# A change to a kernel

A Trainium2 kernel in raw Bass. Each change is traced through the code before it is run; then its result is given, and at the end why.

## The inputs

From the reference program:

~~~python
D_MODEL = 1024
BATCH = 1
SEQ = 1024
DEPTH = 1
DEC_BATCH = 8
DEC_SEQ = 4
PAST_LEN = 2048
PAGE_SIZE = 128
N_HEADS = 8
N_KV_HEADS = 2
HEAD_DIM = 64
Q_GROUP = N_HEADS // N_KV_HEADS
WINDOW = 128
ATTN_WIDTH = N_HEADS * HEAD_DIM
KV_WIDTH = N_KV_HEADS * HEAD_DIM
SGU_GROUPS = 4
SGU_WIDTH = D_MODEL // 2
SGU_GROUP_DIM = SGU_WIDTH // SGU_GROUPS
CHUNK = 128
N_GROUPS = 4
EXPERTS_PER_GROUP = 4
N_EXPERTS = N_GROUPS * EXPERTS_PER_GROUP
TOP_K = 2
D_EXPERT = 256
D_IN = ATTN_WIDTH + 2 * KV_WIDTH + 2 * SGU_WIDTH + 2 * D_MODEL
EPS = 1e-6
NEG_INF = -1e30
kernel_name = "hybrid_swa_sink_sgu_hmoe_step"
_drawn_inputs = setup_inputs
def setup_inputs(seed: int = 0) -> dict:
    key = jax.random.key(seed)
    ks = jax.random.split(key, 26)
    def nrm(k, shape, scale):
        return jax.random.normal(k, shape, jnp.float32) * scale
    cache_shape = (DEPTH, DEC_BATCH, WINDOW, N_KV_HEADS, HEAD_DIM)
    return {
        "x_prompt": nrm(ks[0], (BATCH, SEQ, D_MODEL), 1.0),
        "x_sample": nrm(ks[1], (DEC_BATCH, DEC_SEQ, D_MODEL), 1.0),
        "cache_k_win": nrm(ks[2], cache_shape, 1.0),
        "cache_v_win": nrm(ks[3], cache_shape, 1.0),
        "norm1_g": 1.0 + nrm(ks[4], (DEPTH, D_MODEL), 0.02),
        "w_in": nrm(ks[5], (DEPTH, D_MODEL, D_IN), D_MODEL ** -0.5),
        "q_norm_g": 1.0 + nrm(ks[6], (DEPTH, HEAD_DIM), 0.02),
        "k_norm_g": 1.0 + nrm(ks[7], (DEPTH, HEAD_DIM), 0.02),
        "attn_sinks": nrm(ks[8], (DEPTH, N_HEADS), 0.5),
        "ln_v_g": 1.0 + nrm(ks[9], (DEPTH, SGU_WIDTH), 0.02),
        "ln_v_b": nrm(ks[10], (DEPTH, SGU_WIDTH), 0.02),
        "w_spatial": nrm(ks[11], (DEPTH, SGU_GROUPS, CHUNK, CHUNK), 0.5 * CHUNK ** -0.5),
        "b_spatial": 1.0 + nrm(ks[12], (DEPTH, SGU_GROUPS, CHUNK), 0.1),
        "w_branch_a": nrm(ks[13], (DEPTH, ATTN_WIDTH, D_MODEL), ATTN_WIDTH ** -0.5),
        "w_branch_b": nrm(ks[14], (DEPTH, SGU_WIDTH, D_MODEL), SGU_WIDTH ** -0.5),
        "w_out": nrm(ks[15], (DEPTH, D_MODEL, D_MODEL), D_MODEL ** -0.5),
        "norm2_g": 1.0 + nrm(ks[16], (DEPTH, D_MODEL), 0.02),
        "w_router_group": nrm(ks[17], (DEPTH, D_MODEL, N_GROUPS), D_MODEL ** -0.5),
        "b_router_group": nrm(ks[18], (DEPTH, N_GROUPS), 0.01),
        "w_router_expert": nrm(ks[19], (DEPTH, D_MODEL, N_EXPERTS), D_MODEL ** -0.5),
        "b_router_expert": nrm(ks[20], (DEPTH, N_EXPERTS), 0.01),
        "w_exp_gate": nrm(ks[21], (DEPTH, N_EXPERTS, D_MODEL, D_EXPERT), D_MODEL ** -0.5),
        "w_exp_up": nrm(ks[22], (DEPTH, N_EXPERTS, D_MODEL, D_EXPERT), D_MODEL ** -0.5),
        "w_exp_down": nrm(ks[23], (DEPTH, N_EXPERTS, D_EXPERT, D_MODEL), D_EXPERT ** -0.5),
    }
def setup_inputs(seed=0):
    import zlib
    import numpy as np
    out = dict(_drawn_inputs(seed))
    spreads = {}
    factors = {'q_norm_g': 7.52,
     'k_norm_g': 2.701,
     'attn_sinks': 64.0,
     'ln_v_g': 24.016,
     'ln_v_b': 22.647,
     'b_router_group': 3.91,
     'b_router_expert': 12.592,
     'norm2_g': 3.42}
    for name, (base, spread) in spreads.items():
        noise = np.random.default_rng([zlib.crc32(name.encode()), seed]).standard_normal(out[name].shape)
        drawn = base * np.exp(spread * noise) if base else spread * noise
        out[name] = __import__('jax').numpy.asarray(drawn.astype(out[name].dtype))
    for name, factor in factors.items():
        out[name] = (out[name] * factor).astype(out[name].dtype)
    return out
~~~

## The kernel

This version passes the check below. Parts that the changes do not touch are left out, as marked.

~~~python
import itertools
import math
from contextlib import ExitStack
import concourse.bass as bass
from concourse import mybir
F32 = mybir.dt.float32
F32R = mybir.dt.float32r
I32 = mybir.dt.int32
ALU = mybir.AluOpType
ACT = mybir.ActivationFunctionType
AX_X = mybir.AxisListType.X
P = 128
D = 1024
KD = D // P
SEQ = 1024
DEC_B, DEC_T = 8, 4
NS = DEC_B * DEC_T
NTOK = SEQ + NS
PT = SEQ // P
NT = PT + 1
# ... lines 21 to 26 left out
SG = 4
# ... lines 28 to 33 left out
TC = NTOK // 3
EARLY = ((0,), (1,), ())
LATE = sum(len(ks) for ks in EARLY)
NG, EPG = 4, 4
NE = NG * EPG
NR = NG + NE
# ... lines 40 to 43 left out
MOST_STEPS = (2 * NTOK + NE * (SLOT - 1)) // SLOT
MOST_STEPS += MOST_STEPS % 2
# ... lines 46 to 51 stand in the diff
DMA = 16
def rows(t):
    return P if t < PT else NS
def toks(t):
    return slice(t * P, t * P + rows(t))
# ... lines 57 to 62 left out
        mm = eng.matmul(out, ll, rh, start=False, stop=last and k == nk - 1)
# ... lines 64 to 66 left out
def bank(psum, n):
    return psum[:, n, :]
# ... lines 69 to 74 left out
        self.eng, self.sem, self.n = eng, sem, 0
    def did(self, ins):
        self.n += 1
        ins.then_inc(self.sem, 1)
        self.eng.wait_ge(self.sem, self.n)
class Flow:
    def __init__(self, sem, start=2):
        self.sem, self.start = sem, start
# ... lines 83 to 86 left out
    def wait(self, eng, n):
        eng.wait_ge(self.sem, self.after(n))
# ... lines 89 to 91 left out
def attention_phase(nc, io, keep, psum):
    ident, hT, oaT = keep["ident"], (keep["hT_hi"], keep["hT_lo"]), (keep["oaT_hi"], keep["oaT_lo"])
    SK = WIN + NS
    with ExitStack() as ctx:
        def sb(name, shape, dt=F32):
            return ctx.enter_context(nc.sbuf_tensor(name, shape, dt))
# ... lines 98 to 100 left out
        def sem(name):
            keep["used"].append(keep["early_semaphores"].enter_context(nc.semaphore("a_" + name)))
            return keep["used"][-1]
# ... lines 104 to 106 left out
        _, pT_spread = brief((("ahead_of_pT", [P, SG * NTOK + 2 * KD * P]), ("pT_spread", [P, SPREAD])))
        keep["mixT"] = mixT = keep["mixing"].enter_context(nc.sbuf_tensor("mixT", [P, SG, NTOK], F32))
# ... lines 109 to 162 left out
        w_mixT_s = keep["lg"][0:NS, :, :].rearrange("p t n -> p (t n)")[:, 0:SG * NS].rearrange("p (h n) -> p h n", h=SG)
# ... lines 164 to 169 left out
        act_step, dve_step, pool_step = sem("act_step"), sem("dve_step"), sem("pool_step")
# ... lines 171 to 193 left out
        v_const_in, zeroed, blocks_in = sem("v_const_in"), sem("v_zeroed"), sem("v_blocks_in")
# ... lines 195 to 216 left out
        def _(sp):
            def load_x(t):
# ... lines 219 to 222 left out
                sp.dma_start(x_rows[0:rows(t), :], io["x"][toks(t), :]).then_inc(x_came, DMA)
            def load_xT(t):
# ... lines 225 to 228 left out
                sp.dma_start(xT_tile[t % 2][:, :, 0:rows(t)], io["xT"][:, :, toks(t)]).then_inc(xT_came[t % 2], DMA)
# ... lines 230 to 266 left out
            sp.wait_ge(zeroed, 1)
# ... lines 268 to 284 left out
            sp.dma_start(io["new_vs"].rearrange("a b t g c -> (a b t) (g c)"), vs[0:NS, PT % 2, :]).then_inc(vs_stored, DMA)
            sp.wait_ge(vs_stored, DMA)
        @block.gpsimd
        def _(pool):
# ... lines 289 to 303 left out
            def h_low(t):
                for half in range(2):
                    pool.wait_ge(h_hi_made, 2 * t + half + 1)
                    ks = slice(4 * half, 4 * half + 4)
                    pool.tensor_tensor(hT[1][:, ks, toks(t)], h_raw[:, half, :, 0:rows(t)],
                                       hT[0][:, ks, toks(t)].bitcast(F32), ALU.subtract).then_inc(h_lo_made, 1)
# ... lines 310 to 347 left out
            pool.memset(w_mixT_s[:, :, :], 0.0).then_inc(zeroed, 1)
# ... lines 349 to 354 left out
            for t in range(NT):
# ... lines 356 to 360 left out
                if t == PT - 1:
                    pool.wait_ge(vs_made, t)
                    pool.wait_ge(zeroed, 1)
                    pool.wait_ge(blocks_in, DMA * DEC_B)
                    pool.affine_select(out=w_mixT_s[:, :, :], in_=w_mixT_s[:, :, :], compare_op=ALU.is_ge, fill=0.0, base=0,
                                       pattern=[[0, SG], [1, NS]], channel_multiplier=-1).then_inc(mix_ready, 1)
# ... lines 367 to 377 left out
        def _(act):
# ... lines 379 to 383 left out
            def first_normalise():
                act.wait_ge(x_rstd, 1)
                act.activation(x_norm[:, :], x_rows, ACT.Copy, scale=xrs[:, 0:1]).then_inc(x_normed, 1)
            def diagonal(t):
# ... lines 388 to 392 left out
                act.activation(diag[0:n, 0:n], ident[0:n, 0:n], ACT.Copy, scale=xrs[0:n, t:t + 1]).then_inc(diag_made, 1)
            def h_high(t):
                for half in range(2):
                    act.wait_ge(h_scaled, 2 * t + half + 1)
                    act.activation(hT[0][:, 4 * half:4 * half + 4, toks(t)], h_raw[:, half, :, 0:rows(t)],
                                   ACT.Copy).then_inc(h_hi_made, 1)
            def copy_q(t):
# ... lines 400 to 403 left out
                act.activation(z[0:n, 0:AW], bank(psum, 0)[0:n, 0:AW], ACT.Copy).then_inc(z_copied, 1)
# ... lines 405 to 408 left out
            def copy_kv(t):
# ... lines 410 to 413 left out
                act.activation(z[0:n, AW:], bank(psum, 1)[0:n, 0:KVW], ACT.Copy).then_inc(act_step, 1)
                if t >= 4:
                    act.wait_ge(o_made, 2 * (t - 2))
                act.activation(v_ring[0:n, t % 4, :], bank(psum, 1)[0:n, KVW:2 * KVW], ACT.Copy).then_inc(z_copied, 1)
                act.wait_ge(act_step, t + 1)
                act.activation(z_sq[0:n, AW:], z[0:n, AW:], ACT.Square).then_inc(z_squared, 1)
            def copy_qT(t):
# ... lines 421 to 426 left out
                if t < PT:
                    for gp in range(2):
                        gs = slice(2 * gp, 2 * gp + 2)
                        act.activation(qT[:, gs, :], src[:, gs, :], ACT.Copy, scale=qk_gain[:, 0:1]).then_inc(qT_copied, 1)
# ... lines 431 to 443 left out
            def copy_rT(t):
# ... lines 445 to 447 left out
                act.activation(rT, bank(psum, 0), ACT.Copy).then_inc(rT_copied, 1)
            def oa_high(t):
# ... lines 450 to 455 left out
                act.activation(oaT[0][:, :, toks(t)], src.rearrange("p (k c) -> p k c", k=KE)[:, :, 0:rows(t)],
                               ACT.Copy).then_inc(oa_hi_made, 1)
            square(0)
            first_normalise()
            for n, c in enumerate(W_ORDER):
                act.wait_ge(w_in[c], DMA)
                act.activation(w_hi[:, :, c * P:(c + 1) * P], raw[c], ACT.Copy).then_inc(w_hi_made, 1)
# ... lines 463 to 467 left out
            def vs_high(c):
                act.wait_ge(vs_in[c], DMA)
                act.wait_ge(q_made, NT)
                act.activation(w_hi[:, :, c * P:(c + 1) * P], vs_raw[c], ACT.Copy).then_inc(vs_hi_made, 1)
# ... lines 472 to 523 left out
            act.activation(first_u[1][:, :, :], first_u[0][:, :, :], ACT.Copy).then_inc(first_hi_made, 1)
# ... lines 525 to 529 left out
        def _(pe):
# ... lines 531 to 589 left out
            def qk_turn(t):
# ... lines 591 to 599 left out
                pe.transpose(bank(psum, 1)[:, KT_AT:KT_AT + n], k_norm[0:n, :, :].rearrange("p k d -> p (k d)"),
                             ident[0:n, 0:n]).then_inc(qkT_made, 1)
# ... lines 602 to 769 left out
            product(pe, u_bank(psum, 0)[:, 0:TC], lambda k: (first_u[1][:, k, :], first_u[2][:, k, :]),
                    lambda k: (hT[0][:, k, 0:TC], hT[1][:, k, 0:TC]), KD).then_inc(first_made, 1)
# ... lines 772 to 774 left out
        def _(dve):
# ... lines 776 to 781 left out
            def first_h_scale():
                dve.wait_ge(first_turned, 1)
                for half in range(2):
                    ks = slice(4 * half, 4 * half + 4)
                    dve.tensor_tensor(h_raw[:, half, :, :], bank(psum, 6 + half).rearrange("p (k c) -> p k c", k=4),
                                      g1[:, ks].unsqueeze(2).broadcast_to([P, 4, P]), ALU.mult).then_inc(h_scaled, 1)
# ... lines 788 to 807 left out
            def k_scale(t):
# ... lines 809 to 812 left out
                dve.tensor_tensor(k_norm[0:n, :, :], z[0:n, AW:].rearrange("p (k d) -> p k d", d=HD),
                                  qkr[0:n, HEADS:].unsqueeze(2).broadcast_to([n, KV, HD]), ALU.mult).then_inc(k_normed, 1)
                if t == PT:
                    dve.wait_ge(k_out_stored, DMA)
                if t >= PT - 1:
                    dve.wait_ge(k_normed, t + 1)
                    dve.tensor_tensor(k_out[0:n, :, :], k_norm[0:n, :, :],
                                      k_gain[0:n, :].unsqueeze(1).broadcast_to([n, KV, HD]), ALU.mult).then_inc(k_out_made, 1)
# ... lines 821 to 854 left out
            def invert_dens(t):
# ... lines 856 to 861 left out
                dve.tensor_copy(o_sb[:, :, :, :].rearrange("p g k d -> p (g k) d"),
                                rden[:, :, :].rearrange("p a n -> p (a n)").unsqueeze(2).broadcast_to([P, HEADS, HD])).then_inc(rd_made, 1)
# ... lines 864 to 867 left out
            def oa_low(t):
                dve.wait_ge(oa_hi_made, t + 1)
                src = o_n if t < PT else bank(psum, 4)
                dve.tensor_tensor(oaT[1][:, :, toks(t)],
                                  src.rearrange("p (k c) -> p k c", k=KE)[:, :, 0:rows(t)],
                                  oaT[0][:, :, toks(t)].bitcast(F32), ALU.subtract).then_inc(oa_lo_made, 1)
# ... lines 874 to 944 left out
            def add_bias(t):
                n = rows(t)
                dve.wait_ge(mixed, t + 1)
                out, sums = mixT[:, :, toks(t)], bank(psum, 6 + t % 2).rearrange("p (h i) -> p h i", h=SG)[:, :, 0:n]
                add = b_mix[:, :, :]
                if t == PT:
                    out, sums = (a.rearrange("p h (b t) -> p h b t", b=DEC_B) for a in (out, sums))
                    add = b_mix_s[:, :, :].unsqueeze(2).broadcast_to([P, SG, DEC_B, DEC_T])
                dve.tensor_tensor(out, sums, add, ALU.add).then_inc(mix_added, 1)
# ... lines 954 to 973 left out
            dve.tensor_scalar(ntop[:, :, 0:1], top[:, 0:KV].unsqueeze(2), -1.0, None, ALU.mult).then_inc(ss_ready, 1)
# ... lines 975 to 1003 left out
def sgu_gate_phase(nc, io, keep, psum):
    first_g = keep["first_g"]
    hT, mixT, obT = (keep["hT_hi"], keep["hT_lo"]), keep["mixT"], (keep["obT_hi"], keep["obT_lo"])
    with ExitStack() as ctx:
        def sb(name, shape, dt=F32):
            return ctx.enter_context(nc.sbuf_tensor(name, shape, dt))
        def sem(name):
            return keep["semaphores"].enter_context(nc.semaphore("u_" + name))
# ... lines 1012 to 1056 left out
        def _(act):
# ... lines 1058 to 1061 left out
            def high(q, j):
                act.wait_ge(w_in[j], (q + j) * (DMA // 2))
                u_made.wait(act, 3 * q - 4)
                act.activation(weights[j][1][:, :, :], weights[j][0][:, :, :], ACT.Copy).then_inc(w_hi_made.sem, 1)
            def step(q, j):
                next_chunk(q, j, high)
                if is_last(q):
                    act.wait_ge(first_in, DMA)
                    act.activation(first_g[1][:, :, :], first_g[0][:, :, :], ACT.Copy).then_inc(first_hi_made, 1)
                for c in range(3):
# ... lines 1072 to 1076 left out
                    act.activation(obT[0][:, bass.ds(q, 1), c * TC:(c + 1) * TC], ob[:, b, :].unsqueeze(1),
                                   ACT.Copy).then_inc(hi_made.sem, 1)
            over_chunks(act, step)
        @block.tensor
        def _(pe):
            u_made.begin(pe)
            def step(q, j):
# ... lines 1084 to 1086 left out
                for c in range(3):
# ... lines 1088 to 1092 left out
                    else:
                        product(pe, u_bank(psum, c)[:, 0:TC], lambda k: (hi[:, k, :], lo[:, k, :]),
                                lambda k: (hT[0][:, k, part], hT[1][:, k, part]), KD).then_inc(u_made.sem, 1)
# ... lines 1096 to 1098 left out
            product(pe, bank(psum, gate_pair(0, 0))[:, 0:TC], lambda k: (first_g[1][:, k, :], first_g[2][:, k, :]),
                    lambda k: (hT[0][:, k, 0:TC], hT[1][:, k, 0:TC]), KD).then_inc(first_made, 1)
# ... lines 1101 to 1124 left out
def gates_phase(nc, io, keep, psum):
    hT, h2 = (keep["hT_hi"], keep["hT_lo"]), keep["h2"]
    branch = ((keep["oaT_hi"], keep["oaT_lo"]), (keep["obT_hi"], keep["obT_lo"]))
    KB = KD + KE
    with ExitStack() as ctx:
        def sb(name, shape, dt=F32):
            return ctx.enter_context(nc.sbuf_tensor(name, shape, dt))
        def sem(name):
            return keep["semaphores"].enter_context(nc.semaphore("g_" + name))
# ... lines 1134 to 1158 left out
        def _(sp):
            def load(q, d, ab):
                if not is_first(q):
                    w_hi_made.wait(sp, q - 1)
                    w_lo_made.wait(sp, q - 1)
                    sp.dma_start(w_raw[:, :, :].rearrange("p k c -> p (k c)").unsqueeze(1),
# ... lines 1165 to 1170 left out
        def _(act):
            w_hi_made.begin(act)
            gated.begin(act)
            def weights(q, ab):
                act.wait_ge(w_in, DMA * q)
                made.wait(act, 3 * q - 4)
                act.activation(split(q, ab)[0][:, :, :], w_raw[:, :, :], ACT.Copy).then_inc(w_hi_made.sem, 1)
            def first_out():
                act.wait_ge(out_in, DMA)
                made.wait(act, 3 * 2 * KD - 4)
                act.activation(keep["first_o"][0], w_raw[:, 0:KD, :], ACT.Copy).then_inc(w_hi_made.sem, 1)
# ... lines 1182 to 1196 left out
            def h2_high(k):
                act.activation(hT[0][:, k, :], h2[:, k, :], ACT.Copy).then_inc(h2_hi, 1)
# ... lines 1199 to 1201 left out
        def _(pe):
            made.begin(pe)
            def step(q, d, ab):
# ... lines 1205 to 1208 left out
                def of_hidden(c):
                    part = slice(c * TC, (c + 1) * TC)
                    return product(pe, bank(psum, gate_pair(ab, c))[:, 0:TC], lambda k: (hi[:, k, :], lo[:, k, :]),
                                   lambda k: (hT[0][:, k, part], hT[1][:, k, part]), KD)
# ... lines 1213 to 1234 left out
        def _(dve):
# ... lines 1236 to 1247 left out
            def step(q, d, ab):
# ... lines 1249 to 1254 left out
                for c in range(3):
                    u = 3 * q + c
                    if is_last(q):
                        for k in EARLY[c]:
                            dve.wait_ge(h2_hi, k + 1)
                            dve.tensor_tensor(hT[1][:, k, :], h2[:, k, :], hT[0][:, k, :].bitcast(F32), ALU.subtract).then_inc(h2_lo, 1)
# ... lines 1261 to 1264 left out
                    dve.tensor_tensor(out, bank(psum, gate_pair(ab, c) + 1)[:, 0:TC].unsqueeze(1), gate[:, (ab + c) % 2, :].unsqueeze(1),
# ... lines 1266 to 1271 left out
def wait(eng, sem, n):
    if n > 0:
        eng.wait_ge(sem, n)
def routing_constants(nc, stack):
    def sb(name, shape, dt=F32):
        return stack.enter_context(nc.sbuf_tensor("c_" + name, shape, dt))
    return {"lower": sb("lower", [P, P]), "shares": sb("shares", [P, P]), "slots": sb("slots", [P, P]),
            "steps": sb("steps", [P, EVEN]), "whole_steps": sb("whole_steps", [P, EVEN]), "prio": sb("prio", [P, NT, EPG]),
            "number": sb("number", [P, NT]), "spare": sb("spare", [P, 1]), "zeros": sb("zeros", [P, P]),
            "minus_half": sb("minus_half", [P, NT]), "starts": sb("starts", [P, NE, NT + 1]),
# ... lines 1282 to 1288 stand in the diff
    gather_at, scatter_at, step_plan = keep["gather_at"], keep["scatter_at"], keep["step_plan"]
    gu_raw = gu_flat.rearrange("p b (k n) -> p b k n", k=KD)
# ... lines 1291 to 1294 left out
    with ExitStack() as ctx:
        def sb(name, shape, dt=F32):
# ... lines 1297 to 1303 stand in the diff
            return merging.enter_context(nc.sbuf_tensor(name, shape, dt))
        w_raw = brief_sb("o_w_raw", [P, 2, KD, P])
        w_hi, w_lo = brief_sb("o_w_hi", [P, 2, KD, P], F32R), brief_sb("o_w_lo", [P, 2, KD, P], F32R)
        xT = brief_sb("xT_chunk", [P, 2, NTOK])
        g2_rows, squares = brief_sb("g2_rows", [P, D]), brief_sb("squares", [P, NT, P])
        yT = brief_sb("yT", [P, 2, NTOK])
        merging.close()
        dn_hi, dn_lo = sb("x_dn_hi", [P, 2, KF * D], F32R), sb("x_dn_lo", [P, 2, KF * D], F32R)
        sb("behind_dn", [P, 3 * 2 * KD * P + 2 * NTOK - 4 * KF * D])
# ... lines 1313 to 1315 left out
        sb("behind_xT", [P, 2 * NTOK - 2 * KD * P])
        hT_flat = [h[:, :, :].rearrange("p k n -> p (k n)") for h in hT]
        gu_hi, gu_lo = (h[:, 0:2 * KD * 2 * DE].rearrange("p (b k n) -> p b k n", b=2, k=KD) for h in hT_flat)
        hidT_hi, hidT_lo = (h[:, 2 * KD * 2 * DE:2 * KD * 2 * DE + KF * P].rearrange("p (k c) -> p k c", k=KF) for h in hT_flat)
        token_room = yT[:, :, :].rearrange("p b n -> p (b n)")
        routed_floats = [0]
        def brief(shape, dt=F32):
# ... lines 1323 to 1325 left out
            part = token_room[:, at:at + n]
# ... lines 1327 to 1330 left out
        logits = brief([NT, NR])
        eq, pick = brief([NT, NG + 1, EPG]), brief([NT, NG + 1, EPG])
        chosen = brief([2, NT, NE])
        before, g_exp = brief([NE, NT + 1]), brief([NT, NG])
        assert routed_floats[0] == KD * P
        yss, r2 = brief([NT]), brief([NT])
        assert routed_floats[0] <= NTOK
# ... lines 1338 to 1341 left out
        wts = brief([2, NT])
        step_at = brief([NE + 1])
# ... lines 1344 to 1349 stand in the diff
        factors = y_behind[:, 2 * NT * (P + EVEN) + PLANNED * NE:][:, 0:4 * NT * EVEN].rearrange("p (n t v s) -> p n t v s", n=2, t=NT, v=2)
        hot = y_behind[:, 2 * NT * (P + EVEN) + PLANNED * NE + 4 * NT * EVEN:][:, 0:2 * NT * EVEN].rearrange("p (n t s) -> p n t s", n=2, t=NT)
# ... lines 1352 to 1355 left out
        const_in = sem("const_in")
        w_in, x_in = [sem("w_in_even"), sem("w_in_odd")], [sem("x_in_even"), sem("x_in_odd")]
        h2_hi, h2_lo, w_r_made, zeroed = sem("h2_hi"), sem("h2_lo"), sem("w_r_made"), sem("zeroed")
# ... lines 1359 to 1368 stand in the diff
        g_shifted, g_exped, e_shifted, e_exped = sem("g_shifted"), sem("g_exped"), sem("e_shifted"), sem("e_exped")
        sums_ready, sums_made, found_made = sem("sums_ready"), sem("sums_made"), sem("found_made")
# ... lines 1371 to 1414 left out
        def _(sp):
# ... lines 1416 to 1421 left out
            def store(d):
                sp.wait_ge(y_copied, d + 1)
                sp.wait_ge(y_rest, d + 1)
                sp.dma_start(io["y"][0:SEQ, chunk(d)].rearrange("(t p) c -> p t c", p=P),
                             y[:, 0:PT, chunk(d)]).then_inc(keep["stored"], DMA)
                sp.wait_ge(gained, d + 1)
                sp.dma_start(io["hn"][0:SEQ, chunk(d)].rearrange("(t p) c -> p t c", p=P),
                             squares[:, 0:PT, :]).then_inc(keep["hn_stored"], DMA)
                sp.dma_start(io["hn"][SEQ:NTOK, chunk(d)], squares[0:NS, PT, :]).then_inc(keep["hn_stored"], DMA)
            load_w(1)
# ... lines 1432 to 1438 stand in the diff
            sp.wait_ge(zeros_made, 1)
            sp.dma_start(io["y"][NTOK:NTOK + SLOT, :].rearrange("n (k c) -> n k c", c=P),
                         consts["zeros"][:, :].unsqueeze(1).broadcast_to([P, KD, P])).then_inc(keep["stored"], DMA)
# ... lines 1442 to 1472 left out
            sp.dma_start(io["y"][SEQ:NTOK, :], y[0:NS, PT, :]).then_inc(keep["stored"], DMA)
# ... lines 1474 to 1488 left out
        def _(pool):
            step = Step(pool, pool_step)
# ... lines 1491 to 1496 stand in the diff
            did(pool.memset(c["lower"][:, :], 1.0 / SLOT))
            did(pool.affine_select(out=c["lower"][:, :], in_=c["lower"][:, :], compare_op=ALU.is_ge, fill=0.0, base=-1,
# ... lines 1499 to 1505 left out
            did(pool.iota(c["spare"][:, :], [[1, 1]], base=NTOK + 1, channel_multiplier=1, **kw))
            for q in range(NS, P, 32):
# ... lines 1508 to 1514 left out
            pool.memset(c["plan"][:, :, :], 0.0).then_inc(constants_made, 1)
# ... lines 1516 to 1519 left out
            pool.tensor_tensor(r2[:, :], yss[:, :], consts["minus_half"][:, :], ALU.pow).then_inc(rooted, 1)
            def gather(s, r):
# ... lines 1522 to 1524 left out
                pool.indirect_dma_start(xg[:, r, :], None, io["hn"], bass.IndirectOffsetOnAxis(take_at[:, r:r + 1], 0),
                                        bounds_check=NTOK - 1, oob_is_err=False).then_inc(gathered[r], DMA)
            def scatter(s, j):
# ... lines 1528 to 1533 left out
                pool.indirect_dma_start(io["y"], bass.IndirectOffsetOnAxis(put_at[:, j:j + 1], 0), out[:, j, :], None,
                                        bounds_check=NTOK - 1, oob_is_err=False, compute_op=ALU.add).then_inc(added, DMA)
# ... lines 1536 to 1539 left out
            def last(used):
# ... lines 1541 to 1546 left out
                pool.indirect_dma_start(io["y"], bass.IndirectOffsetOnAxis(last_at[:, 0:1], 0), last_out, None,
                                        bounds_check=NTOK - 1, oob_is_err=False, compute_op=ALU.add).then_inc(added, DMA)
# ... lines 1549 to 1567 left out
        def _(act):
            def weights(d):
                act.wait_ge(w_in[d % 2], DMA * ((d + 1) // 2))
                wait(act, made, 3 * (d - 1))
                act.activation(w_hi[:, d % 2], w_raw[:, d % 2], ACT.Copy).then_inc(w_hi_made, 1)
            def keep_y(d):
# ... lines 1574 to 1579 left out
                for b, t0, t1 in BANKS[0:2]:
                    ins = act.activation(y[:, t0:t1, chunk(d)], bank(psum, 5 + b).rearrange("p (t c) -> p t c", c=P), ACT.Copy)
                ins.then_inc(y_copied, 1)
            for k in range(LATE, KD):
                act.activation(hT[0][:, k, :], h2[:, k, :], ACT.Copy).then_inc(h2_hi, 1)
            for f in (gu_hi_made, dn_hi_made, xT_hi_made, silu_made, hidT_hi_made, out_made):
                f.begin(act)
            def up_high(n, half):
                buf, ks = (n % 2 if isinstance(n, int) else bass.ds(n % 2, 1)), slice(half * KH, (half + 1) * KH)
                act.activation(gu_hi[:, buf, ks], gu_raw[:, buf, ks], ACT.Copy).then_inc(gu_hi_made.sem, 1)
            for d in range(KD):
                if d + 1 < KD:
                    weights(d + 1)
                if d == KD - 1:
                    act.wait_ge(gu_landed, 2)
                    act.wait_ge(front_made, 1)
# ... lines 1596 to 1598 left out
            act.wait_ge(front_made, 2)
            up_high(0, 1)
            def keep_last_y():
                act.wait_ge(turned_first, 1)
                act.wait_ge(routed, KD - 1)
                for t in range(ACT_TILES):
                    if t == 4:
                        act.wait_ge(turned, KD)
# ... lines 1607 to 1612 stand in the diff
                ins.then_inc(y_copied, 1)
            keep_last_y()
            act.wait_ge(made, 3 * KD)
            up_high(1, 0)
            def down_high(n):
                buf = n % 2 if isinstance(n, int) else bass.ds(n % 2, 1)
                act.wait_ge(dn_landed, n + 1)
                act.activation(dn_hi[:, buf], dn_raw[:, buf], ACT.Copy).then_inc(dn_hi_made.sem, 1)
            def tokens_high(s, j):
                up_made.wait(act, s - 2)
                for half in range(2):
                    xT_made.wait(act, 2 * s + half)
                    act.activation(xT_hi[:, j, half * KH:(half + 1) * KH, :].rearrange("p k c -> p (k c)"),
                                   bank(psum, half), ACT.Copy).then_inc(xT_hi_made.sem, 1)
            def hidden_high(s):
                hidT_made.wait(act, s)
                down_made.wait(act, s - 1)
                act.activation(hidT_hi[:, :, :].rearrange("p k c -> p (k c)"), bank(psum, 4)[:, 0:DE], ACT.Copy).then_inc(hidT_hi_made.sem, 1)
            def evict(s, row):
                down_made.wait(act, s)
                add_turn.wait(act, s - 1)
                act.activation(row, psum[:, 5:7, :].rearrange("p a c -> p (a c)"), ACT.Copy).then_inc(out_made.sem, 1)
# ... lines 1635 to 1663 left out
            act.activation(slot_wr[:, :, :], bank(psum, 7)[:, 0:2 * EVEN].rearrange("p (a s) -> p a s", a=2)[:, :, 0:PLANNED],
                           ACT.Copy).then_inc(slots_made, 1)
# ... lines 1666 to 1669 left out
        def _(pe):
# ... lines 1671 to 1673 left out
            def term(d, c, k, first, last):
                part = slice(c * TC, (c + 1) * TC)
                hi, lo = split(d)
                return product(pe, out_bank(d, c)[:, 0:TC], lambda _: (hi[:, k, :], lo[:, k, :]),
                               lambda _: (hT[0][:, k, part], hT[1][:, k, part]), 1, first, last)
# ... lines 1679 to 1683 left out
            def back(d):
# ... lines 1685 to 1688 left out
                for b, t0, t1 in LAST_BANKS if d == KD - 1 else BANKS:
                    for t in range(t0, t1):
                        n = rows(t)
                        if d == KD - 1 and t == TILES_FIRST:
                            pe.wait_ge(evicted, 3 * (d + 1))
                        mm = pe.transpose(bank(psum, 5 + b)[0:n, (t - t0) * P:(t - t0 + 1) * P], yT[:, j, toks(t)], ident[:, :])
                    if d == KD - 1 and b == 0:
# ... lines 1696 to 1706 stand in the diff
                    mm = term(0, c, k, k == 0, k == KD - 1)
                    if k == KD - 1:
# ... lines 1709 to 1716 left out
            for half in range(2):
# ... lines 1718 to 1721 left out
                mm.then_inc(front_made, 1)
                if half == 0:
                    back(KD - 2)
            for c in range(3):
                for k in range(KH, KD):
# ... lines 1727 to 1732 stand in the diff
                pe.wait_ge(gathered[r], times(s, r))
                for half in range(2):
                    xT_lo_made.wait(pe, 2 * s - 2 + half)
                    for k in range(KH):
                        ks = slice((half * KH + k) * P, (half * KH + k + 1) * P)
                        mm = pe.transpose(bank(psum, half)[:, k * P:(k + 1) * P], xg[:, r, ks], ident[:, :])
# ... lines 1739 to 1751 left out
            def hidden_turn(s):
                hid_made.wait(pe, s)
                hidT_lo_made.wait(pe, s - 1)
                for f in range(KF):
                    mm = pe.transpose(bank(psum, 4)[:, f * P:(f + 1) * P], hid[:, f * P:(f + 1) * P], ident[:, :])
# ... lines 1757 to 1777 left out
            def stay_warm(n, b=4):
                for _ in range(n):
                    pe.matmul(bank(psum, b)[:, 0:P], ident[:, :], ident[:, :], start=True, stop=True)
            def find(n, t0, t1, start, stop):
                for t in range(t0, t1):
                    mm = pe.matmul(bank(psum, 4)[:, 0:EVEN], in_slot[:, n, t, :], in_step[:, n, t, :], start=start and t == t0,
# ... lines 1784 to 1790 stand in the diff
            pe.matmul(bank(psum, 0)[:, 0:width], consts["shares"][:, :], before[:, :, :].rearrange("p e t -> p (e t)"),
                      start=False, stop=True).then_inc(sums_made, 1)
            stay_warm(20)
# ... lines 1794 to 1797 left out
            stay_warm(6, 5)
# ... lines 1799 to 1811 left out
            stay_warm(7, 5)
# ... lines 1813 to 1819 left out
        def _(dve):
# ... lines 1821 to 1824 left out
            def evict(d, c):
                part = slice(c * TC, (c + 1) * TC)
                dve.wait_ge(made, 3 * d + c + 1)
                if c == 0:
                    dve.wait_ge(x_in[d % 2], DMA * (d // 2 + 1))
                    wait(dve, routed, d - 1)
                dve.tensor_tensor(yT[:, d % 2, part], out_bank(d, c)[:, 0:TC], xT[:, d % 2, part], ALU.add).then_inc(evicted, 1)
# ... lines 1832 to 1843 stand in the diff
                wait(dve, gained, d)
                wait(dve, keep["hn_stored"], 2 * DMA * d)
                dve.tensor_tensor(squares[0:NS, PT, :], y[0:NS, PT, chunk(d)], y[0:NS, PT, chunk(d)], ALU.mult).then_inc(sample_squared, 1)
# ... lines 1847 to 1849 left out
            def gain(d):
                dve.wait_ge(y_copied, d + 1)
                dve.wait_ge(summed, d + 1)
                dve.tensor_tensor(squares[:, :, :], y[:, :, chunk(d)], g2_rows[:, chunk(d)].unsqueeze(1).broadcast_to([P, NT, P]),
# ... lines 1854 to 1859 left out
            for f in (gu_lo_made, dn_lo_made, xT_lo_made, hid_made, hidT_lo_made):
                f.begin(dve)
# ... lines 1862 to 1878 stand in the diff
                if d + 1 < KD:
                    if d > 0:
                        weights(d + 1)
                    evict(d, 0)
                    if d > 0:
# ... lines 1884 to 1890 stand in the diff
                    up_low(0, 1)
                    evict(d, 0)
# ... lines 1893 to 1897 left out
            dve.tensor_copy(y[0:NS, PT, chunk(KD - 1)], last[0:NS, PT - ACT_TILES]).then_inc(y_rest, 1)
            dve.wait_ge(y_rest, KD)
            dve.wait_ge(last_kept, 1)
            dve.wait_ge(constants_made, 1)
            for t in range(ACT_TILES, NT):
                n = rows(t)
# ... lines 1904 to 1907 left out
            def tt(out, a, b, op):
                did(dve.tensor_tensor(out, a, b, op))
            def over_last(a, n):
                return a.unsqueeze(2).broadcast_to([P, a.shape[1], n])
# ... lines 1912 to 1914 left out
                dve.tensor_tensor(dn_lo[:, buf], dn_raw[:, buf], dn_hi[:, buf].bitcast(F32), ALU.subtract).then_inc(dn_lo_made.sem, 1)
            dve.wait_ge(squared, KD)
# ... lines 1917 to 1928 stand in the diff
            f_logits = logits[:, :, :].rearrange("p t (g e) -> p (t g) e", e=EPG)
            f_top = top5[:, :, :].rearrange("p t g -> p (t g)")
            did(dve.tensor_reduce(f_top, f_logits, AX_X, ALU.max))
            tt(f_eq, f_logits, over_last(f_top, EPG), ALU.is_equal)
            tt(eq[:, :, :, :], eq[:, :, :, :], prio, ALU.mult)
            did(dve.tensor_reduce(pr_top[:, :], f_eq, AX_X, ALU.max))
            did(dve.scalar_tensor_tensor(f_pick, f_eq, 0.5, over_last(pr_top[:, :], EPG), ALU.max, ALU.is_equal))
# ... lines 1936 to 1938 left out
            tt(f_eq, f_eq, over_last(f_second, EPG), ALU.is_equal)
            tt(eq[:, :, :, :], eq[:, :, :, :], prio, ALU.mult)
            did(dve.tensor_reduce(pr_top[:, :], f_eq, AX_X, ALU.max))
            tt(f_eq, f_eq, over_last(pr_top[:, :], EPG), ALU.is_equal)
            g_pick = pick[:, :, 0, :]
            for n, picks in enumerate((pick, eq)):
                tt(chosen[:, n, :, :].rearrange("p t (e g) -> p t g e", g=NG), picks[:, :, 1:, :],
                   g_pick.unsqueeze(3).broadcast_to([P, NT, NG, EPG]), ALU.mult)
            marks = consts["marks"][:, 0:NE * (NT + 1)].rearrange("p (e t) -> p e t", e=NE)
            tt(marks[:, :, 1:NT + 1], *(chosen[:, n, :, :].rearrange("p t e -> p e t") for n in range(2)), ALU.add)
            dve.tensor_tensor_scan(before[:, :, :].rearrange("p e t -> p (e t)"), consts["starts"][:, :, :].rearrange("p e t -> p (e t)"),
                                   consts["marks"][:, 0:NE * (NT + 1)], 0.0, ALU.mult, ALU.add).then_inc(sums_ready, 1)
            dve.tensor_tensor(g_exp[:, :, :], logits[:, :, 0:NG], over_last(top5[:, :, 0], NG), ALU.subtract).then_inc(g_shifted, 1)
            tt(e_gap[:, :, :], second[:, :, 1:], top5[:, :, 1:], ALU.subtract)
            tt(e_gap[:, :, :], e_gap[:, :, :], g_pick, ALU.mult)
            dve.tensor_reduce(ratio[:, :], e_gap[:, :, :], AX_X, ALU.add).then_inc(e_shifted, 1)
            dve.wait_ge(sums_made, 1)
            sums = bank(psum, 0)[:, 0:NE * (NT + 1)].rearrange("p (e t) -> p e t", e=NE)
            used_steps = consts["used"][:, 1:]
            did(dve.tensor_scalar(used_steps, sums[:, :, NT], MIDDLE, WHOLE, ALU.add, ALU.add))
            did(dve.tensor_scalar(used_steps, used_steps, -WHOLE, 1.0, ALU.add, ALU.max))
            did(dve.tensor_tensor_scan(step_at[:, :], consts["each"][:, :], consts["used"][:, :], -MIDDLE, ALU.mult, ALU.add))
            tt(place[:, :, :], sums[:, :, 0:NT], over_last(step_at[:, 0:NE], NT), ALU.add)
            tt(chosen[:, :, :, :], chosen[:, :, :, :],
               place[:, :, :].rearrange("p e t -> p t e").unsqueeze(1).broadcast_to([P, 2, NT, NE]), ALU.mult)
# ... lines 1964 to 1969 left out
            whole_steps = consts["whole_steps"][:, :].unsqueeze(1).broadcast_to([P, NT, EVEN])
            for n in range(2):
                tt(hot[:, n, :, :], whole_steps, over_last(slot_hi[:, n, :], EVEN), ALU.is_equal)
                dve.tensor_tensor(in_step[:, n, :, :], hot[:, n, :, :], over_last(consts["number"][:, :], EVEN),
# ... lines 1974 to 1977 left out
                dve.tensor_tensor(in_slot[:, n, 0:tiles, :], consts["slots"][:, :].unsqueeze(1).broadcast_to([P, tiles, P]),
                                  over_last(slot_lo[:, n, 0:tiles], P), ALU.is_equal).then_inc(pairs_made, 1)
# ... lines 1980 to 1983 left out
            tt(wts[:, 0, :], wts[:, 0, :], g_sum[:, :], ALU.mult)
# ... lines 1985 to 1988 left out
            tt(wts[:, 0, :], wts[:, 0, :], r2[:, :], ALU.mult)
            tt(wts[:, 1, :], wts[:, 0, :], ratio[:, :], ALU.mult)
            for n in range(2):
                for v, value in enumerate((wts[:, n, :], r2[:, :])):
                    dve.tensor_tensor(factors[:, n, :, v, :], hot[:, n, :, :], over_last(value, EVEN), ALU.mult).then_inc(factors_made, 1)
# ... lines 1994 to 2001 left out
            tt(empty[:, :], empty[:, :], number, ALU.add)
            did(dve.tensor_scalar(scatter_at[:, :], empty[:, :], -1.0, None, ALU.add))
            step_end, plan_f = step_at[:, 1:], consts["plan"]
            tt(ended[:, :, :], step_end.unsqueeze(1).broadcast_to([P, PLANNED, NE]),
               consts["steps"][:, 0:PLANNED].unsqueeze(2).broadcast_to([P, PLANNED, NE]), ALU.is_le)
# ... lines 2007 to 2009 left out
            tt(is_new[:, 0:PLANNED - 1], expert_f[:, 1:PLANNED], expert_f[:, 0:PLANNED - 1], ALU.is_gt)
# ... lines 2011 to 2050 left out
def hybrid_layer(nc, io):
    with ExitStack() as ctx:
        def sb(stack, name, shape, dt=F32):
            return stack.enter_context(nc.sbuf_tensor(name, shape, dt))
        ctx.enter_context(nc.allow_non_contiguous_dma(reason="small per-row constants"))
        psum = ctx.enter_context(nc.psum_tensor("psum", [P, 8, 512], F32))
        keep = {"ident": sb(ctx, "ident", [P, P]), "semaphores": ctx}
# ... lines 2058 to 2061 left out
        keep["lg"] = sb(ctx, "lg", [P, NT, NR])
# ... lines 2063 to 2104 left out
def kernel(**inputs):
# ... lines 2106 to 2135 left out
    w_router = np.concatenate([np.asarray(inputs["w_router_group"])[0], np.asarray(inputs["w_router_expert"])[0]], axis=1)
# ... lines 2137 to 2144 left out
    io = {}
# ... lines 2146 to 2149 left out
        io[name] = nc.dram_tensor("out_" + name, shape, F32, kind="ExternalOutput").ap()
# ... lines 2151 to 2156 left out
~~~

## The check

Each version is built for the chip and then run in the instruction-level simulator with its race detector on. The run must end, and the outputs must be finite and agree with the reference within bounds. A version can fail by a data race, a semaphore race, a deadlock, NaN or inf, wrong values, a read of memory that it has not written, or a refusal by the build. The simulator fills memory that was never written with NaN and refuses most reads of bytes that still belong to an earlier tile.

## Change 1, to the kernel above

~~~diff
--- before.py
+++ after.py
@@ -46,6 +46,10 @@
 PLANNED = MOST_STEPS + 5
 EVEN = PLANNED + PLANNED % 2
 SMALL = KD + 2 + HD + HEADS + KV
+QUAD = 32
+QUADS = P // QUAD
+QTOK = SEQ // QUADS
+QT = QTOK // P
 WHOLE = 1.5 * (1 << 23)
 MIDDLE = (SLOT - 1) / (2 * SLOT)
 FAR = 1 << 20
@@ -1282,7 +1286,7 @@
             "marks": sb("marks", [P, NE * (NT + 1) + 1]), "each": sb("each", [P, NE + 1]), "used": sb("used", [P, NE + 1]),
             "plan": sb("plan", [P, 2, PLANNED + 1])}
 def merge_moe_phase(nc, io, keep, psum):
-    hT, ident, y, lg = (keep["hT_hi"], keep["hT_lo"]), keep["ident"], keep["y"], keep["lg"]
+    hT, ident, y = (keep["hT_hi"], keep["hT_lo"]), keep["ident"], keep["y"]
     h2 = keep["h2"]
     gu_flat, dn_raw = keep["gu_raw"], keep["dn_raw"]
     bias, consts, slot_wr = keep["bias"], keep["consts"], keep["slot_wr"]
@@ -1297,7 +1301,9 @@
             return ctx.enter_context(nc.sbuf_tensor(name, shape, dt))
         def sem(name):
             return keep["semaphores"].enter_context(nc.semaphore("x_" + name))
-        g2, w_r = sb("g2_t", [P, KD]), sb("w_router", [P, KD, NR])
+        g2 = sb("g2_t", [P, KD])
+        w_r_flat = keep["lg"][:, :, :].rearrange("p t n -> p (t n)")
+        w_r = w_r_flat[:, 0:KD * NR].rearrange("p (k n) -> p k n", k=KD)
         square_sums = keep["square_sums"]
         merging = ExitStack()
         def brief_sb(name, shape, dt=F32):
@@ -1344,6 +1350,7 @@
         slot, slot_hi, slot_lo = brief([2, NT]), brief([2, NT]), brief([2, NT])
         empty, expert_f, is_new = brief([PLANNED]), brief([PLANNED]), brief([PLANNED])
         assert routed_floats[0] <= 2 * NTOK
+        lgT = token_room[:, NTOK:NTOK + QTOK]
         y_behind = y[:, RING - 1:, :].rearrange("p t c -> p (t c)")
         in_slot, in_step = keep["in_slot"], keep["in_step"]
         ended = y_behind[:, 2 * NT * (P + EVEN):2 * NT * (P + EVEN) + PLANNED * NE].rearrange("p (s e) -> p s e", e=NE)
@@ -1359,10 +1366,10 @@
         w_hi_made, w_lo_made = sem("w_hi_made"), sem("w_lo_made")
         made, evicted = sem("made"), sem("evicted")
         turned, routed = sem("turned"), sem("routed")
-        logits_added, constants_made, front_made = sem("logits_added"), sem("constants_made"), sem("front_made")
+        lgT_copied, lg_turned, constants_made, front_made = sem("lgT_copied"), sem("lg_turned"), sem("constants_made"), sem("front_made")
         turned_first, last_kept = sem("turned_first"), sem("last_kept")
         y_copied, y_rest, squared, summed = sem("y_copied"), sem("y_rest"), sem("squared"), sem("summed")
-        pool_step, zeros_made = sem("pool_step"), sem("zeros_made")
+        pool_step, zeros_made, w_r_zeroed = sem("pool_step"), sem("zeros_made"), sem("w_r_zeroed")
         sample_squared, gained = sem("sample_squared"), sem("gained")
         stored, hn_stored, gu_in, dn_in = keep["stored"], keep["hn_stored"], keep["gu_in"], keep["dn_in"]
         dve_step, meaned, rooted = sem("dve_step"), sem("meaned"), sem("rooted")
@@ -1432,7 +1439,7 @@
             load_x(0)
             sp.dma_start(g2[:, :], io["norm2_t"]).then_inc(const_in, DMA)
             sp.dma_start(g2_rows[:, :], io["norm2_g"][0].partition_broadcast(P)).then_inc(const_in, DMA)
-            sp.dma_start(w_r[:, :, :], io["w_router"]).then_inc(const_in, DMA)
+            sp.dma_start(w_r, io["w_router"]).then_inc(const_in, DMA)
             sp.dma_start(bias[:, :], io["b_router"].partition_broadcast(P)).then_inc(const_in, DMA)
             load_w(2)
             load_x(1)
@@ -1491,6 +1498,7 @@
             did = step.did
             c = consts
             kw = dict(allow_small_or_imprecise_dtypes=True)
+            pool.memset(w_r_flat[:, KD * NR:], 0.0).then_inc(w_r_zeroed, 1)
             pool.memset(c["zeros"][:, :], 0.0).then_inc(zeros_made, 1)
             did(pool.memset(c["minus_half"][:, :], -0.5))
             did(pool.memset(c["shares"][:, :], 1.0 / SLOT))
@@ -1607,6 +1615,8 @@
                     ins = act.activation(yT[:, KD % 2, t * P:(t + 1) * P], bank(psum, 5 + t // 4)[:, t % 4 * P:(t % 4 + 1) * P], ACT.Square,
                                          accum_out=square_sums[:, t, KD - 1:KD])
                 ins.then_inc(squared, 1)
+                act.wait_ge(routed, KD)
+                act.activation(lgT, bank(psum, 3)[:, 0:QTOK], ACT.Copy).then_inc(lgT_copied, 1)
                 for b, t0, t1 in LAST_BANKS[0:2]:
                     ins = act.activation(y[:, t0:t1, chunk(KD - 1)],
                                          bank(psum, 5 + b).rearrange("p (t c) -> p t c", c=P)[:, 0:t1 - t0], ACT.Copy)
@@ -1696,11 +1706,17 @@
                         mm.then_inc(turned_first, 1)
                 mm.then_inc(turned, 1)
                 pe.wait_ge(w_r_made, 1)
-                wait(pe, logits_added, d)
-                for t in range(NT):
-                    mm = pe.matmul(bank(psum, 3)[0:rows(t), t * NR:(t + 1) * NR], yT[:, j, toks(t)], w_r[:, d, :],
-                                   start=True, stop=True)
-                mm.then_inc(routed, 1)
+                wait(pe, w_r_zeroed, 1)
+                for q in range(QUADS):
+                    pe.matmul(bank(psum, 3)[q * QUAD:(q + 1) * QUAD, 0:QTOK], w_r_flat[:, d * NR:d * NR + QUAD], yT[:, j, q * QTOK:(q + 1) * QTOK],
+                              start=d == 0, stop=d == KD - 1)
+                pe.matmul(bank(psum, 4)[0:NS, 0:NR], yT[:, j, toks(PT)], w_r[:, d, :], start=d == 0,
+                          stop=d == KD - 1).then_inc(routed, 1)
+            def logits_turn():
+                pe.wait_ge(lgT_copied, 1)
+                for h in range(QT):
+                    mm = pe.transpose(bank(psum, 3)[:, QTOK + h * P:QTOK + (h + 1) * P], lgT[:, h * P:(h + 1) * P], ident[:, :])
+                mm.then_inc(lg_turned, 1)
             for k in range(KD):
                 wait(pe, h2_lo, k - LATE + 1)
                 for c in range(3):
@@ -1727,6 +1743,7 @@
                     mm = term(KD - 1, c, k, False, k == KD - 1)
                 mm.then_inc(made, 1)
             back(KD - 1)
+            logits_turn()
             for f in (xT_made, up_made, hidT_made, down_made):
                 f.begin(pe)
             def token_turn(s, r):
@@ -1784,7 +1801,7 @@
                                    stop=stop and t == t1 - 1)
                 return mm
             pe.wait_ge(rooted, 1)
-            stay_warm(16)
+            stay_warm(16, 1)
             pe.wait_ge(sums_ready, 1)
             width = NE * (NT + 1)
             pe.matmul(bank(psum, 0)[:, 0:width], consts["lower"][:, :], consts["marks"][:, 1:1 + width], start=True, stop=False)
@@ -1832,12 +1849,6 @@
             def rest(d):
                 dve.wait_ge(turned, d + 1)
                 dve.tensor_copy(y[0:NS, PT, chunk(d)], bank(psum, 7)[0:NS, 0:P]).then_inc(y_rest, 1)
-            def add_logits(d):
-                dve.wait_ge(routed, d + 1)
-                wait(dve, logits_added, d)
-                sums = bank(psum, 3)[:, 0:NT * NR].rearrange("p (t r) -> p t r", r=NR)
-                dve.tensor_tensor(lg[:, 0:PT, :], lg[:, 0:PT, :], sums[:, 0:PT], ALU.add)
-                dve.tensor_tensor(lg[0:NS, PT, :], lg[0:NS, PT, :], sums[0:NS, PT], ALU.add).then_inc(logits_added, 1)
             def sum_squares(d):
                 dve.wait_ge(y_rest, d + 1)
                 wait(dve, summed, d)
@@ -1862,17 +1873,15 @@
             for k in range(LATE, KD):
                 dve.wait_ge(h2_hi, k - LATE + 1)
                 dve.tensor_tensor(hT[1][:, k, :], h2[:, k, :], hT[0][:, k, :].bitcast(F32), ALU.subtract).then_inc(h2_lo, 1)
-            dve.memset(lg[:, :, :], 0.0).then_inc(zeroed, 1)
             dve.memset(y[:, PT, :], 0.0).then_inc(zeroed, 1)
             dve.wait_ge(const_in, DMA * 4)
-            dve.tensor_tensor(w_r[:, :, :], w_r[:, :, :], g2[:, :].unsqueeze(2).broadcast_to([P, KD, NR]), ALU.mult).then_inc(w_r_made, 1)
+            dve.tensor_tensor(w_r, w_r, g2[:, :].unsqueeze(2).broadcast_to([P, KD, NR]), ALU.mult).then_inc(w_r_made, 1)
             weights(1)
             dve.wait_ge(made, 3)
             dve.memset(squares[:, PT, :], 0.0).then_inc(zeroed, 1)
-            dve.wait_ge(zeroed, 3)
+            dve.wait_ge(zeroed, 2)
             def keep_up(d):
                 rest(d)
-                add_logits(d)
                 sum_squares(d)
                 gain(d)
             for d in range(KD):
@@ -1884,7 +1893,6 @@
                         keep_up(d - 1)
                 else:
                     rest(d - 1)
-                    add_logits(d - 1)
                     up_low(0, 0)
                     sum_squares(d - 1)
                     gain(d - 1)
@@ -1917,12 +1925,16 @@
             dve.wait_ge(summed, KD)
             did(dve.tensor_reduce(yss[:, :], square_sums[:, :, :], AX_X, ALU.add))
             dve.tensor_scalar(yss[:, :], yss[:, :], 1.0 / D, EPS, ALU.mult, ALU.add).then_inc(meaned, 1)
-            add_logits(KD - 1)
+            did(dve.memset(logits[:, PT, :], 0.0))
             dve.wait_ge(keep["hn_stored"], 2 * DMA * (KD - 1))
             gain(KD - 1)
-            dve.wait_ge(logits_added, KD)
             dve.wait_ge(rooted, 1)
-            tt(logits[:, :, :], lg[:, :, :], over_last(r2[:, :], NR), ALU.mult)
+            dve.wait_ge(routed, KD)
+            tt(logits[0:NS, PT, :], bank(psum, 4)[0:NS, 0:NR], r2[0:NS, PT:NT].broadcast_to([NS, NR]), ALU.mult)
+            dve.wait_ge(lg_turned, 1)
+            tt(logits[:, 0:PT, :].rearrange("p (q h) r -> p q h r", h=QT),
+               bank(psum, 3)[:, QTOK:2 * QTOK].rearrange("p (h q r) -> p q h r", h=QT, r=QUAD)[:, :, :, 0:NR],
+               r2[:, 0:PT].rearrange("p (q h) -> p q h", h=QT).unsqueeze(3).broadcast_to([P, QUADS, QT, NR]), ALU.mult)
             tt(logits[:, :, :], logits[:, :, :], bias[:, :].unsqueeze(1).broadcast_to([P, NT, NR]), ALU.add)
             f_eq, f_pick = (a[:, :, :, :].rearrange("p t g e -> p (t g) e") for a in (eq, pick))
             prio = consts["prio"][:, :, :].unsqueeze(2).broadcast_to([P, NT, NG + 1, EPG])
~~~

### Trace

1. The diff, in order.
   - Constants: QUAD=32, QUADS=4, QTOK=1024/4=256, QT=2.
   - `lg` leaves the phase. `w_r` is now a view of `keep["lg"]` ([P, 9*20=180] floats): `w_r_flat` is all 180, `w_r` the first 160.
   - `lgT` = `token_room[:, 1056:1312]`.
   - Semaphores: `logits_added` goes; `lgT_copied`, `lg_turned`, `w_r_zeroed` come. The w_router DMA goes to the view.
   - Pool: memset of floats 160:180. ACT: waits `routed` 8, copies bank 3 to `lgT`.
   - PE: `back` accumulates in bank 3 (four quadrants, 256 columns) and bank 4 ([0:32, 0:20]). `logits_turn` writes bank 3, columns 256:512. The first `stay_warm` moves to bank 1.
   - DVE: `add_logits` and the `lg` memset go, the `zeroed` wait becomes 2, and the logits are read from banks 4 and 3.

2. Weight view. For d=0 the stationary slice is floats 0:32, for d=3 it is 60:92, for d=7 it is 140:172. The last stays within 180. Floats 0:160 come from the DMA and are scaled in place by DVE after `const_in` reaches 64, which takes all four DMAs. Floats 160:180 come from `pool.memset(w_r_flat[:, KD * NR:], 0.0)`. PE waits `w_r_made` and `w_r_zeroed` before the first product. Output rows 20 to 31 of a quadrant hold products of the next d's columns, finite and unused. Nothing unwritten is read. The attention phase used this buffer as `w_mixT_s`, floats 0:128. The removed DVE memset of `lg` already began this phase by overwriting it; the lines between are not printed.

3. Shapes and tiles. Each product has K=128, M=32, N=256, output at partitions 0, 32, 64, 96. The Trainium skill (PSUM page) gives the zero region as bank times written quadrants, so the four `start=d == 0` matmuls clear four separate quadrants. Could the sample product destroy quadrant 0's sums? It goes to bank 4, so its start clears other bits. d=1 to 7 accumulate with start False. The 256 fp32 columns fit a bank. The row position is the same for all, so the hazard of different row tiles writing one bank does not arise.

4. Other users of banks 3 and 4 while sums are open. Printed `back` transposes use banks 5 and up, LAST_BANKS included as far as printed. `stay_warm` runs after all merging. `term` writes `out_bank(d, c)`, whose definition is left out, so whether it ever names bank 4 cannot be read here. That matters because d=7's first-half terms are open across `back(KD - 2)`. No printed line puts it there.

5. End of merging on PE and ACT. In `back(7)` PE posts `turned` 8, then runs four bank-3 matmuls, then the bank-4 matmul that carries `routed` 8. The TensorE page of the Trainium skill says MATMULs complete in program order, so `routed` 8 covers bank 3. ACT in `keep_last_y` waits `turned` 8 at t=4, posts `squared`, waits `routed` 8, copies, posts `lgT_copied`. PE waits that, transposes, posts `lg_turned`. Is there a cycle? Between `turned` and `routed` PE waits only for `w_r_made` and `w_r_zeroed`, both long met. ACT's later `y_copied` depends on nothing after `routed` 8. DVE waits `rooted`, which needs Pool after `meaned`, posted by DVE earlier. `gain(7)` needs `y_copied` 8, which needs only PE's `routed`. No cycle shows.

6. `lgT` storage. It is flat floats 1056:1312, that is `yT[:, 1, 0:256]`, and d=7 has j=1: the very buffer `back(7)` reads. The copy waits `routed` 8, posted by the last PE reader, so the overwrite follows all reads. ACT's Square scratch is `yT[:, KD % 2]`, half 0. The `brief` tiles such as `wts`, `step_at` and `slot` appear to share half 1 (the cursor lines are hidden). Their printed DVE writes come after `dve.wait_ge(lg_turned, 1)`, hence after the PE reads of `lgT`. The storage overlaps, but the lifetimes do not.

7. The early DVE writes. The memset of `logits[:, PT, :]` lands in half 0 (flat 160:180), where ACT Square scratch lies; DVE waited `squared` 8 first. PE's d=6 reads of half 0 are covered: ACT waits `routed` KD-1=7 before those squares, and `squared` carries it. `yss` and `r2`, past float 1024, overlap d=6's sample columns and are covered by the same chain. So losing `add_logits`' waits on `routed` opens nothing here. In the loop, `evict(d, 0)` keeps `wait(dve, routed, d - 1)`: d=2 needs 1, d=7 needs 6, matching reuse of the half two steps later.

8. Index mapping. Bank 3 row q*32+r, column c is router r for token q*256+c. Transpose h takes columns h*128 onward and writes column 256+h*128+q*32+r at partition p. Token q*256+h*128+p lies in tile 2q+h. The view `(h q r) -> p q h r`, `logits` as `(q h)` and `r2` as `(q h)` agree: q=0,h=0 is tile 0; q=1,h=1 is tile 3; q=3,h=1 is tile 7. `[..., 0:NR]` drops the stray rows. Sample rows use `r2[0:32, 8:9]` broadcast to 20. Rows 32:128 of tile 8 are the memset zero plus bias, the same value as the old zero times `r2`, plus bias.

9. Legality. Each DVE multiply has one PSUM and one SBUF input, three free dims, fp32 output to SBUF. The ACT copy is PSUM to SBUF. Pool touches only SBUF. Transposes write fp32 with fp32 input, 128 by 128. `did` on the memset orders it before the overlapping write to rows 0:32, and each `tt` waits its predecessor, bias add included.

10. Bank conflicts. ACT reads bank 3 while PE is held at `lgT_copied`; DVE reads bank 3 after `lg_turned`. DVE reads bank 4 after `routed` 8. The next bank-4 writer is `stay_warm(20)`, behind `sums_ready`, which DVE posts long after its logits reads. `stay_warm(16, 1)` may run while DVE reads banks 3 and 4, and bank 1's last evictions were waited for by `evicted` 24 in `back(7)`. Left at bank 4, it could have met that read.

11. Counts. `zeroed` now has the y and squares memsets, 2, matching the wait. Space shrinks by 640 bytes; later buffers in this phase shift together, and the printed paddings `behind_dn` and `behind_xT` are relative to each other. Whether `keep["first_o"]` depends on an absolute place is not printed.

12. Weighing. Every new access has a closing line. The riskiest is `lgT` over the live half of `yT`, closed by `act.wait_ge(routed, KD)` with `lg_turned` before the reuse. The residue is hidden `out_bank` against bank 4, and hidden placement. The forecast is that the run ends with matching outputs.

Verdict before the run: it passes the check (chance of passing: 80 in 100).

### Result

The version passed the check. It also gave the right result on a Trainium2 chip.

## Why change 1 passed

A near version failed with a data race:

~~~text
PsumBankConflict: PSUM bank conflict (core 0): DVE READ(psum) and the earlier PE WRITE(psum) both use PSUM bank 4, partitions 0-31, and nothing orders them: the earlier instruction is PE instruction #3845 and engine DVE is only synchronized with PE instructions through #3834.
Prior Instruction I-6841 :  PE Matmult out=[dt.float32@psum_set+2048:[[4096, 128], [1, 128]]] in=[dt.float32@ident_set:[[128, 128], [1, 128]], dt.float32@ident_set:[[128, 128], [1, 128]]] start_tensor_calc=True stop_tensor_calc=True tile_size=(128, 128) tile_position=(0, 0) 
[cut]
~~~

From that version to this one:

~~~diff
--- before.py
+++ after.py
@@ -1802,5 +1802,5 @@
                 return mm
             pe.wait_ge(rooted, 1)
-            stay_warm(16)
+            stay_warm(16, 1)
             pe.wait_ge(sums_ready, 1)
             width = NE * (NT + 1)
~~~

The easiest place to break was bank 4. After `rooted`, DVE reads the sample sums in `bank(psum, 4)[0:NS, 0:NR]`, while PE waits for the same `rooted` and begins warm-up matmuls. Nothing orders the two. `routed` holds DVE behind the merging products, but not PE behind the DVE read. PE next waits for DVE at `pe.wait_ge(sums_ready, 1)`, after the warm-up. `stay_warm(16, 1)` writes bank 1, which DVE does not read there.

The near version had `stay_warm(16)`, whose default is `b=4`. Its message names a PE write of ident by ident, 128 columns, at element offset 2048 = 4 × 512, so bank 4, against a DVE read on partitions 0-31. PE instruction #3845 lies beyond #3834, the last that DVE is synchronized with. The DVE side is not quoted; it is likely the 32-row sample multiply. The old kernel could warm up in bank 4 because DVE's printed logit reads used bank 3.

The deciding rule comes from the message and from the Trainium skill's PSUM page: two engines on one bank and quadrant must be ordered, even at different addresses. The later `stay_warm(20)` may use bank 4, since `sums_ready` follows the DVE read.

The trace in hindsight. Step 10 decided it: it named the DVE read of bank 4, the move to bank 1 and the clash that bank 4 would have brought. Step 9 is false in a detail: "Each DVE multiply has one PSUM and one SBUF input, three free dims". The 8-tile multiply has three; the sample multiply, `[NS, NR]`, has one. Its legality is unaffected. Step 4 left `out_bank` open and step 11 left `first_o` open, both on left-out lines; the pass and the right result on the chip settle that neither broke this run. Step 5 rests on left-out Pool lines for `rooted` after `meaned`. Step 12 ranked `lgT` over `yT` as riskiest, while the failing neighbour broke at bank 4.

To carry over. When a change moves a result into another PSUM bank, check every PE write to that bank, warm-up matmuls with a default bank included, that can run between the result's last product and its reader.
